# A change to a kernel

A Trainium2 kernel in Tile for eight cores. Each change is traced through the code before it is run; then its result is given, and at the end why.

## The inputs

From the reference program:

~~~python
D_MODEL = 1024
BATCH = 1
SEQ = 4096
DEPTH = 1
CHUNK = 64
N_MIXERS = 4
HEAD_DIM = 64
W_MIX = D_MODEL
N_HEADS = W_MIX // HEAD_DIM
N_KV_HEADS = 4
KV_W = N_KV_HEADS * HEAD_DIM
SWA_WINDOW = 128
SWA_PREV_CHUNKS = SWA_WINDOW // CHUNK - 1
CHUNK_PREV = 8
REL_CLIP = 128
CONV_WIDTH = 3
N_MEM = 256
MEM_HEADS = 4
MEM_HEAD_DIM = 128
MEM_W = MEM_HEADS * MEM_HEAD_DIM
BRANCH_W = W_MIX + MEM_W
DECAY_LORA = 64
ICLR_LORA = 64
RWKV_HEADS = N_HEADS
RWKV_HEAD_DIM = HEAD_DIM
GN_EPS = 64e-5
NORM_EPS = 1e-6
NEG_INF = -1e30
P_A = 3 * W_MIX
P_B = W_MIX + 2 * KV_W
P_C = 3 * W_MIX
P_D = 3 * W_MIX + DECAY_LORA + ICLR_LORA
P_MIX = (P_A, P_B, P_C, P_D)
kernel_name = 'interleaved_chunk_causal_hybrid_trunk'
_drawn_inputs = setup_float32
def setup_float32(seed: int = 0) -> dict:
    key = jax.random.key(0)
    ks = jax.random.split(key, 26)
    f32 = jnp.float32
    def nrm(k, shape, scale):
        return jax.random.normal(k, shape, f32) * scale
    n_a, n_b, n_c, n_d = _n_of(0), _n_of(1), _n_of(2), _n_of(3)
    extra = BRANCH_W + MEM_W
    return {
        'x': nrm(ks[0], (BATCH, SEQ, D_MODEL), 1.0),
        'mem': nrm(ks[1], (BATCH, N_MEM, D_MODEL), 1.0),
        'pre_norm': 1.0 + nrm(ks[2], (DEPTH, D_MODEL), 0.1),
        'post_norm': 1.0 + nrm(ks[3], (DEPTH, D_MODEL), 0.1),
        'mem_norm': 1.0 + nrm(ks[4], (DEPTH, D_MODEL), 0.1),
        'w_mem_kv': nrm(ks[5], (DEPTH, D_MODEL, 2 * MEM_W), D_MODEL ** -0.5),
        'w_out': nrm(ks[6], (DEPTH, BRANCH_W, D_MODEL), BRANCH_W ** -0.5),
        'w_in_a': nrm(ks[7], (n_a, D_MODEL, P_A + extra), D_MODEL ** -0.5),
        'conv_a': nrm(ks[8], (n_a, CONV_WIDTH, W_MIX), CONV_WIDTH ** -0.5),
        'w_in_b': nrm(ks[9], (n_b, D_MODEL, P_B + extra), D_MODEL ** -0.5),
        'sinks_b': nrm(ks[10], (n_b, N_HEADS), 1.0),
        'w_in_c': nrm(ks[11], (n_c, D_MODEL, P_C + extra), D_MODEL ** -0.5),
        'relbias_c': nrm(ks[12], (n_c, N_HEADS, 2 * REL_CLIP + 1), 0.5),
        'w_in_d': nrm(ks[13], (n_d, D_MODEL, P_D + extra), D_MODEL ** -0.5),
        'mu_d': jax.random.uniform(ks[14], (n_d, P_D), f32, 0.0, 1.0),
        'w0_d': jax.random.uniform(ks[15], (n_d, W_MIX), f32, -2.0, 4.0),
        'w2_d': nrm(ks[16], (n_d, DECAY_LORA, W_MIX), DECAY_LORA ** -0.5),
        'a0_d': nrm(ks[17], (n_d, W_MIX), 0.5),
        'a2_d': nrm(ks[18], (n_d, ICLR_LORA, W_MIX), ICLR_LORA ** -0.5),
        'kk_d': 0.85 + nrm(ks[19], (n_d, W_MIX), 0.1),
        'ka_d': 1.0 + nrm(ks[20], (n_d, W_MIX), 0.1),
        'rk_d': nrm(ks[21], (n_d, W_MIX), 0.1),
        'lnw_d': 1.0 + nrm(ks[22], (n_d, W_MIX), 0.1),
        'lnb_d': nrm(ks[23], (n_d, W_MIX), 0.02),
    }
def setup_float32(seed=0):
    import zlib
    import numpy as np
    out = dict(_drawn_inputs(seed))
    spreads = {}
    factors = {'mem_norm': 7.083}
    for name, (base, spread) in spreads.items():
        noise = np.random.default_rng([zlib.crc32(name.encode()), seed]).standard_normal(out[name].shape)
        drawn = base * np.exp(spread * noise) if base else spread * noise
        out[name] = __import__('jax').numpy.asarray(drawn.astype(out[name].dtype))
    for name, factor in factors.items():
        out[name] = (out[name] * factor).astype(out[name].dtype)
    return out
def setup_inputs():
    return {k: jnp.asarray(v).astype(jnp.bfloat16) for k, v in setup_float32(0).items()}
~~~

## The kernel

This version passes the check below.

~~~python
from contextlib import ExitStack
import numpy as np
import concourse.bass as bass
from concourse import mybir
from concourse.libnrt import PhysicalAddress, get_dma_mask_from_physical, logical_to_physical_core_id
from concourse.masks import make_identity
BF = mybir.dt.bfloat16
F32 = mybir.dt.float32
ACT = mybir.ActivationFunctionType
ALU = mybir.AluOpType
AX = mybir.AxisListType
ENG = mybir.EngineType
GROUPS = [list(range(8))]
def input_shard_spec():
    ranks = ("core_a", "core_b", "hbm")
    return {"x": (None, ranks, None), "mem": (None, ranks, None), "w_mem_kv": (None, None, ranks)}
def route_to_rank0(arm):
    base = arm.logical - arm.logical % 8
    phys = [logical_to_physical_core_id(base + r, arm.node_id_4) for r in range(8)]
    masks = [get_dma_mask_from_physical(phys[r], phys[0]) for r in range(8)]
    rank = arm.logical % 8
    counts = [bin(m).count("1") for m in masks]
    return rank, PhysicalAddress.from_phys(phys[0], node_id=arm.node_id_4), masks[rank], counts
def kernel(tc, ins, outs):
    nc = tc.nc
    out = outs[0][0]
    x = ins["x"][0]
    D, NK, TC = 1024, 8, 256
    w_in = ins["w_in_a"][0].rearrange("(p k) n -> p k n", p=128)
    w_out = ins["w_out"][0].rearrange("(k p) n -> p k n", p=128)
    w_kv = ins["w_mem_kv"][0].rearrange("(p k) n -> p k n", p=128)
    OFF = {"b": 0, "c": 1024, "u": 2048, "g": 3072, "q": 4608}
    SCALE = 128.0 ** -0.5
    EPS = 1e-6
    table = np.zeros((8, 128, 10), np.float32)
    for r in range(8):
        if r:
            table[r, :, r - 1] = 1
        table[r, :, 8 if r < 4 else 9] = 1
    rank_table = nc.inline_tensor(table.reshape(1024, 10), name="rank_table")
    with (
        tc.tile_pool(name="const", bufs=1) as const,
        tc.tile_pool(name="weights", bufs=1) as wpool,
        tc.tile_pool(name="acts", bufs=1) as acts,
        tc.tile_pool(name="work", bufs=2) as work,
        tc.tile_pool(name="small", bufs=4) as small,
        tc.tile_pool(name="psum", bufs=8, space=bass.MemoryType.PSUM) as psp,
    ):
        def bank(name, dtype=F32):
            return psp.tile([128, 512 if dtype == F32 else 1024], dtype, tag="ps", name=name)
        early = ExitStack()
        mpool = early.enter_context(tc.tile_pool(name="early", bufs=1))
        warm = mpool.tile([128, 128], BF, name="warm")
        nc.vector.memset(warm[:], 0.0)
        eps = const.tile([128, 1], F32, name="eps")
        nc.vector.memset(eps[:], EPS)
        gain = const.tile([128, 2, NK], BF, name="gain")
        root = const.tile([128, 1], F32, name="root")
        xt = [(mpool if t < 2 else acts).tile([128, D], BF, name=f"x{t}") for t in range(4)]
        few = mpool.tile([34, D], BF, name="few")
        mem_raw = mpool.tile([128, 32, NK], BF, name="mem_raw")
        halo_raw = mpool.tile([128, 2, NK], BF, name="halo_raw")
        prm = const.tile([24, 128], BF, name="prm")
        XCUT = 512
        nc.sync.dma_start(out=xt[2][:], in_=x[256:384, :])
        nc.scalar.dma_start(out=gain[:, 0, :], in_=ins["pre_norm"][0].rearrange("(p k) -> p k", p=128))
        nc.scalar.activation(root[:], eps[:], ACT.Sqrt)
        wt = {}
        def load_w(kind, j, load=nc.sync.dma_start):
            t = wpool.tile([128, NK, 256], BF, name=f"w_{kind}{j}")
            o = OFF[kind] + 256 * j
            load(out=t[:], in_=w_in[:, :, o : o + 256])
            wt[kind, j] = t
        def wblk(kind, i, k):
            return wt[kind, i // 2][:, k, (i % 2) * 128 : (i % 2) * 128 + 128]
        for kind, j in (("g", 0), ("g", 1), ("c", 0)):
            wt[kind, j] = wpool.tile([128, NK, 256], BF, name=f"w_{kind}{j}")
        def load_half(kind, j, k):
            o = OFF[kind] + 256 * j
            nc.sync.dma_start(out=wt[kind, j][:, k : k + 4, :], in_=w_in[:, k : k + 4, o : o + 256])
        nc.sync.dma_start(out=xt[3][:], in_=x[384:512, :])
        load_half("g", 0, 0)
        load_half("g", 0, 4)
        load_half("g", 1, 0)
        nc.sync.dma_start(out=few[0:32, :], in_=ins["mem"][0])
        nc.sync.dma_start(out=few[32:34, :], in_=x[254:256, :])
        nc.sync.dma_start(out=halo_raw[:], in_=x[254:256, :].rearrange("t (p k) -> p t k", p=128))
        load_half("g", 1, 4)
        load_half("c", 0, 0)
        load_half("c", 0, 4)
        nc.sync.dma_start(out=gain[:, 1, :], in_=ins["mem_norm"][0].rearrange("(p k) -> p k", p=128))
        nc.sync.dma_start(out=prm[:], in_=ins["conv_a"][0].rearrange("j (k p) -> (j k) p", p=128))
        for kind in "ub":
            load_w(kind, 0)
        for kind in "cub":
            load_w(kind, 1)
        for kind in "gcu":
            load_w(kind, 2)
        nc.sync.dma_start(out=mem_raw[:], in_=ins["mem"][0].rearrange("t (p k) -> p t k", p=128))
        load_w("b", 2)
        wkv = mpool.tile([128, NK, 128], BF, name="wkv")
        nc.sync.dma_start(out=wkv[:], in_=w_kv)
        pid = nc.sync.partition_id()
        sel = const.tile([128, 10], F32, name="sel")
        nc.sync.dma_start(out=sel[:], in_=rank_table[bass.ds(pid * 128, 128), :])
        def goes_after(inst, after, reason):
            tc.add_manual_dep(
                inst.ins, after.ins.name, mybir.DependencyInfo(mybir.DependencyClass.Sync, mybir.DependencyReason.DATA), reason=reason
            )
        def loader(after):
            def load(**kw):
                goes_after(nc.sync.dma_start(**kw), after, "the exchange goes first through the DMA queues")
            return load
        def middle_loads(load):
            load_w("q", 0, load)
            load_w("q", 1, load)
            load_w("g", 3, load)
            load_w("c", 3, load)
        xraw = [acts.tile([128, 64, NK], BF, name=f"xraw{j}") for j in range(2)]
        rsB1 = acts.tile([128, 128], F32, name="rsB1")
        wo = []
        gB = const.tile([128, D], BF, name="gB")
        gS = const.tile([128, 256], BF, name="gS")
        def late_loads(load):
            for kind in "ub":
                load_w(kind, 3, load)
            for j in (4, 5):
                load_w("g", j, load)
            load(out=xt[0][:], in_=x[0:128, :])
            load(out=xt[1][:], in_=x[128:256, :])
            for k in range(4):
                t = wpool.tile([128, 3, D], BF, name=f"wo{k}")
                load(out=t[:], in_=w_out[:, 3 * k : 3 * k + 3, :])
                wo.append(t)
            load(out=gB[:], in_=ins["post_norm"][0].partition_broadcast(128))
            for j in range(4):
                n = slice(32 * (j % 2), 32 * (j % 2) + 32)
                load(out=xraw[j // 2][:, n, :], in_=x[128 + 32 * j : 160 + 32 * j, :].rearrange("t (p k) -> p t k", p=128))
            for q in range(4):
                load(out=gS[32 * q : 32 * q + 32, :], in_=ins["post_norm"][0][256 * q : 256 * q + 256].partition_broadcast(32))
        nhalf = const.tile([128, 1], F32, name="nhalf")
        nc.vector.memset(nhalf[:], -0.5)
        ident = const.tile([128, 128], BF, name="ident")
        make_identity(nc, ident[:])
        prmT = const.tile([128, 40], F32, name="prmT")
        pair_sum = const.tile([128, 64], F32, name="pair_sum")
        nc.gpsimd.tensor_add(pair_sum[:], ident[:, 0:64], ident[:, 64:128])
        piece_sum = const.tile([128, 32], F32, name="piece_sum")
        nc.gpsimd.tensor_add(piece_sum[:], pair_sum[:, 0:32], pair_sum[:, 32:64])
        def rsqrt_pool(dst, ms, rows):
            me = small.tile([128, 1], F32, name="me")
            nc.gpsimd.tensor_scalar(me[:rows, :], ms, EPS, None, ALU.add)
            nc.gpsimd.tensor_tensor(dst, me[:rows, :], nhalf[:rows, :], ALU.pow)
        def squares_dve(xin, rows, cut):
            ms = small.tile([128, 3], F32, name="ms3")
            junkv = mpool.tile([128, D], BF, name="junkv", bufs=1)
            nc.vector.scalar_tensor_tensor(
                junkv[:rows, 0:cut], xin[:, 0:cut], 1.0 / 1024.0, xin[:, 0:cut], ALU.mult, ALU.mult, accum_out=ms[:rows, 1:2]
            )
            return ms
        def squares_act(ms, xin, rows, cut):
            junk = work.tile([128, D], BF, name="junk", bufs=1)
            nc.scalar.activation(junk[:rows, cut:], xin[:, cut:], ACT.Square, scale=1.0 / 32.0, accum_out=ms[:rows, 0:1])
        def root_of(ms, rows):
            nc.vector.tensor_scalar_add(ms[:rows, 2:3], ms[:rows, 1:2], EPS)
            sd = small.tile([128, 1], F32, name="sd")
            nc.scalar.activation(sd[:rows, :], ms[:rows, 0:1], ACT.Sqrt, bias=ms[:rows, 2:3])
            return sd
        def diagonal(rs, rows=128):
            dg = [work.tile([128, 128], BF, name="dg", bufs=6) for _ in range(2)]
            eye = ident[:rows, :rows]
            nc.vector.tensor_scalar_mul(dg[0][:rows, :rows], eye, rs[:rows, 0:1])
            nc.vector.scalar_tensor_tensor(dg[1][:rows, :rows], eye, rs[:rows, 0:1], dg[0][:rows, :rows], ALU.mult, ALU.subtract)
            return dg
        def spread(dg, rows=128):
            ps = bank("rs_ps")
            for j in range(2):
                nc.tensor.matmul(ps[:, 0:rows], ones[:rows, :], dg[j][:rows, :rows], start=j == 0, stop=j == 1)
            return ps
        def spread_sum(t, dg):
            nc.scalar.copy(rsB[:, 2 + 128 * t : 130 + 128 * t], spread(dg)[:, 0:128])
        def root_later(t):
            junk = work.tile([128, D], BF, name="junk", bufs=1)
            ms = small.tile([128, 1], F32, name="ms")
            square = nc.scalar.activation(junk[:], xt[t][:], ACT.Square, scale=1.0 / 32.0, accum_out=ms[:])
            goes_after(square, exps[2], "the tokens come late")
            rs = small.tile([128, 1], F32, name="rs")
            rsqrt_pool(rs[:], ms[:], 128)
            return rs
        def norm_later(t):
            rs = root_later(t)
            xn = work.tile([128, D], BF, name="xn", bufs=1)
            nc.vector.tensor_scalar_mul(xn[:], xt[t][:], rs[:, 0:1])
            return xn
        def to_channels(xn, dst):
            tp = bank("xT_ps", BF)
            tv = tp[:].rearrange("p (k r) -> p k r", k=NK)
            for k in range(NK):
                nc.tensor.transpose(tv[:, k, :], blocks(xn[:])[:, k, :], ident[:])
            nc.vector.tensor_tensor(dst, tv, prmT[:, 0:NK].unsqueeze(2).to_broadcast([128, NK, 128]), ALU.mult)
        def spread_later(dg):
            nc.scalar.copy(rsB1[:], spread(dg)[:, 0:128])
        def norm_raw(j):
            n = slice(64 * j, 64 * j + 64)
            for k in range(NK):
                nc.vector.scalar_tensor_tensor(
                    hT[1][:, k, 128 + n.start : 128 + n.stop], xraw[j][:, :, k], prmT[:, k : k + 1], rsB1[:, n], ALU.mult, ALU.mult
                )
        def blocks(xin):
            return xin.rearrange("t (p k) -> t k p", k=NK)
        def few_diagonal(sd):
            rs = small.tile([128, 1], F32, name="rs")
            nc.vector.reciprocal(rs[:34, :], sd[:34, :])
            return diagonal(rs, 34)
        def few_sum(dg):
            ps = spread(dg, 34)
            nc.scalar.copy(rsB[:, 0:2], ps[:, 32:34])
            return nc.scalar.copy(rsF[:], ps[:, 0:32])
        def gained(dst, raw, j, engine):
            n = raw.shape[1]
            g = prmT[:, NK * j : NK * j + NK].unsqueeze(2).to_broadcast([128, NK, n])
            engine.tensor_tensor(dst, raw.rearrange("p t k -> p k t"), g, ALU.mult)
        def mem_norm():
            gained(mem_g[:], mem_raw[:], 1, nc.gpsimd)
            scale = rsF[:].unsqueeze(1).to_broadcast([128, NK, 32])
            return nc.gpsimd.tensor_tensor(mem_mine[:].rearrange("p (k t) -> p k t", k=NK), mem_g[:], scale, ALU.mult)
        def raw_to_channels(xin):
            tps = [bank("xT_ps", BF) for _ in range(3)]
            for k in range(NK):
                tp, j = (tps[0], k) if k < 4 else (tps[1], k - 4) if k < 7 else (tps[2], 0)
                nc.tensor.transpose(tp[:, j * 128 : j * 128 + 128], blocks(xin[:])[:, k, :], ident[:])
            return tps
        def evacuate(tps, dst):
            g = prmT[:, 0:4].unsqueeze(2).to_broadcast([128, 4, 128])
            nc.vector.tensor_tensor(dst[:, 0:4, :], tps[0][:, 0:512].rearrange("p (k r) -> p k r", k=4), g, ALU.mult)
            for k in range(4, 7):
                nc.scalar.activation(dst[:, k, :], tps[1][:, (k - 4) * 128 : (k - 3) * 128], ACT.Copy, scale=prmT[:, k : k + 1])
            nc.vector.tensor_scalar_mul(dst[:, 7, :], tps[2][:, 0:128], prmT[:, 7:8])
        def gains(j):
            return nc.vector.tensor_copy(prmT[:, NK * j : NK * j + NK], gain[:, j, :])
        def conv_params():
            pt = bank("prmT_ps", BF)
            nc.tensor.transpose(pt[:, 0:24], prm[:], ident[0:24, 0:24])
            nc.vector.tensor_scalar_mul(prmT[:, 16:40], pt[:, 0:24], 0.5)
        hT = [acts.tile([128, NK, TC + 2], BF, name="hTA", tag="hTA"), acts.tile([128, NK, TC], BF, name="hTB")]
        zlast = acts.tile([128, 8, 2], BF, name="zlast")
        zall = acts.tile([128, 8, 16], BF, name="zall")
        zhalo = acts.tile([128, 8, 2], BF, name="zhalo")
        kv_sb = acts.tile([128, 256], BF, name="kv_sb")
        kv_all = acts.tile([128, 8, 256], BF, name="kv_all")
        cur = [slice(2, 258), slice(None)]
        def proj(kind, i, ch, cols=slice(None), ps=None, off=0, between=None, raw=False):
            h = (hR if raw else hT[ch])[:, :, cols]
            n = h.shape[2]
            if ps is None:
                ps = bank("pj")
            for k in range(NK):
                if between and k == NK // 2:
                    between()
                nc.tensor.matmul(ps[:, off : off + n], wblk(kind, i, k), h[:, k, :], start=k == 0, stop=k == NK - 1)
            return ps
        def silu2(g, roots_next=False):
            th = work.tile([128, TC], F32, name="th")
            nc.scalar.activation(th[:], g[:, :TC], ACT.Tanh, scale=0.5)
            if roots_next:
                nc.scalar.activation(root[:], th[:, 0:1], ACT.Sqrt, bias=eps[:, 0:1], scale=0.0)
            sg = work.tile([128, TC], BF, name="sg", bufs=6)
            nc.vector.scalar_tensor_tensor(sg[:], th[:], 1.0, g[:, :TC], ALU.add, ALU.mult)
            return sg
        def mix_block(i, ch, m, sg=None, gate_late=False, raw=False, relief=False, between=None):
            if sg is None and not gate_late:
                sg = silu2(proj("g", i, ch, cur[ch]))
                yield
            c = proj("c", i, ch, raw=raw, between=between)
            cs = work.tile([128, TC + 2], BF, name="cs")
            n = TC + 2 if ch == 0 else TC
            if raw:
                nc.vector.tensor_mul(cs[:], c[:, :n], rsB2[:])
            else:
                nc.scalar.copy(cs[:, :n], c[:, :n])
            yield
            u = proj("u", i, ch, raw=raw)
            z = work.tile([128, TC + 2], BF, name="z", bufs=3)
            nc.vector.tensor_mul(z[:, TC + 2 - n :], cs[:, :n], u[:, :n])
            if ch == 0:
                (nc.scalar.copy if relief else nc.vector.tensor_copy)(zlast[:, i, :], z[:, TC : TC + 2])
            else:
                nc.vector.tensor_copy(z[:, 0:2], zhalo[:, i, :])
            t1 = work.tile([128, TC], BF, name="t1")
            if relief:
                nc.scalar.activation(t1[:], z[:, 0:TC], ACT.Copy, scale=prmT[:, 16 + i : 17 + i])
            else:
                nc.vector.tensor_scalar_mul(t1[:], z[:, 0:TC], prmT[:, 16 + i : 17 + i])
            t2 = work.tile([128, TC], BF, name="t2")
            nc.vector.scalar_tensor_tensor(t2[:], z[:, 1 : TC + 1], prmT[:, 24 + i : 25 + i], t1[:], ALU.mult, ALU.add)
            t3 = work.tile([128, TC], BF, name="t3")
            nc.vector.scalar_tensor_tensor(t3[:], z[:, 2 : TC + 2], prmT[:, 32 + i : 33 + i], t2[:], ALU.mult, ALU.add)
            if gate_late:
                yield
                sg = silu2(proj("g", i, ch, cur[ch]), roots_next=ch == 1)
            t5 = work.tile([128, TC], BF, name="t5")
            nc.vector.tensor_mul(t5[:], t3[:], sg[:])
            yield
            b = proj("b", i, ch, cur[ch], raw=raw)
            nc.vector.tensor_mul(m[:, i, :], t5[:], b[:, :TC])
            yield
        def queries(ch, qT):
            for hd in range(4):
                q = proj("q", hd, ch, cur[ch])
                nc.scalar.activation(qT[:, hd, :], q[:, :TC], ACT.Copy, scale=SCALE)
                yield
        def gates(ch, sgs):
            for hd in range(4):
                sgs.append(silu2(proj("g", 8 + hd, ch, cur[ch])))
                yield
        def run(stages, fillers=()):
            fillers = list(fillers)
            for stage in stages:
                for _ in stage:
                    if fillers:
                        fillers.pop(0)()
            for f in fillers:
                f()
        exps = []
        def attention(qT, pT, m, sgs, extra={}):
            pns = {}
            def scores(t, pair):
                s = bank("s").rearrange("p (e c) -> p e c", e=2)
                for e in range(2):
                    hd = 2 * pair + e
                    nc.tensor.matmul(s[:, e, :], qT[:, hd, t * 128 : (t + 1) * 128], kv_all[:, hd, 0:256], start=True, stop=True)
                nm = small.tile([128, 2], F32, name="nm")
                nc.vector.reduce_max(nm[:], s, AX.X, negate=True)
                p = work.tile([128, 2, 256], BF, name="p")
                sm = small.tile([128, 2], F32, name="sm")
                for e in range(2):
                    last = nc.scalar.activation(p[:, e, :], s[:, e, :], ACT.Exp, bias=nm[:, e : e + 1], accum_out=sm[:, e : e + 1])
                exps.append(last)
                rc = small.tile([128, 2], F32, name="rc")
                nc.vector.reciprocal(rc[:], sm[:])
                pn = work.tile([128, 2, 256], BF, name="pn")
                for e in range(2):
                    nc.vector.tensor_scalar(pn[:, e, :], p[:, e, :], rc[:, e : e + 1], 0.5, ALU.mult, ALU.mult)
                pns[t, pair] = pn
            def transpose(t, pair):
                tp = bank("pT_ps", BF)
                pn = pns.pop((t, pair))
                for j in range(4):
                    nc.tensor.transpose(tp[:, j * 128 : (j + 1) * 128], pn[:, j // 2, (j % 2) * 128 : (j % 2) * 128 + 128], ident[:])
                nc.scalar.copy(pT[:, 4 * pair : 4 * pair + 4, t * 128 : (t + 1) * 128], tp[:, 0:512].rearrange("p (j c) -> p j c", j=4))
            def read(hd):
                o = bank("o")
                for mb in range(2):
                    nc.tensor.matmul(o[:, :TC], kv_all[:, 4 + hd, mb * 128 : (mb + 1) * 128], pT[:, 2 * hd + mb, :], start=mb == 0, stop=mb == 1)
                nc.vector.tensor_mul(m[:, 8 + hd, :], o[:, :TC], sgs[hd][:])
            def slot(*calls):
                def go():
                    for f, t, p in calls:
                        f(t, p)
                return go
            slots = [
                slot((scores, 0, 0)),
                slot(),
                slot((scores, 0, 1)),
                slot(),
                slot((transpose, 0, 0), (scores, 1, 0)),
                slot(),
                slot((transpose, 0, 1), (scores, 1, 1)),
                slot(),
                slot((transpose, 1, 0)),
                slot(),
                slot((transpose, 1, 1)),
                slot(),
            ]
            for i, f in extra.items():
                slots[i] = f
            return slots + [lambda hd=hd: read(hd) for hd in range(4)]
        def out_tile(m, t, xr, korder, o):
            ys, ms2 = [], small.tile([128, 2], F32, name="ms2")
            for hf in range(2):
                y = bank("y")
                for n, k in enumerate(korder):
                    nc.tensor.matmul(y[:], m[:, k, t * 128 : (t + 1) * 128], wo[k // 3][:, k % 3, hf * 512 : (hf + 1) * 512], start=n == 0, stop=n == 11)
                junk = work.tile([128, D], BF, name="junk", bufs=1)
                nc.scalar.activation(junk[:, :512], y[:], ACT.Square, scale=1.0 / 32.0, accum_out=ms2[:, hf : hf + 1])
                ys.append(y)
            ms = small.tile([128, 1], F32, name="ms")
            nc.vector.tensor_add(ms[:], ms2[:, 0:1], ms2[:, 1:2])
            rs = small.tile([128, 1], F32, name="rs")
            rsqrt_pool(rs[:], ms[:], 128)
            for hf in range(2):
                sl = slice(hf * 512, (hf + 1) * 512)
                tm = work.tile([128, 512], BF, name="tm")
                nc.vector.scalar_tensor_tensor(tm[:], ys[hf][:], rs[:, 0:1], gB[:, sl], ALU.mult, ALU.mult)
                nc.vector.tensor_add(o[:, sl], tm[:], xr[:, sl])
        NSUB = 8
        def sub_matmuls(m, s, y, lo, hi, ks):
            for k in ks:
                for q in range(4):
                    nc.tensor.matmul(
                        y[32 * q : 32 * q + 32, 0 : hi - lo],
                        m[:, k, 32 * s : 32 * s + 32],
                        wo[k // 3][:, k % 3, q * 256 + lo : q * 256 + hi],
                        start=k == 8,
                        stop=k == 7,
                        tile_position=(0, 32 * q),
                    )
        def sub_squares(y, lo, hi, ms, yg):
            junk = work.tile([128, D], BF, name="junk", bufs=1)
            nc.scalar.activation(junk[:, : hi - lo], y[:, 0 : hi - lo], ACT.Square, scale=1.0 / 32.0, accum_out=ms)
            nc.vector.tensor_mul(yg[:, lo:hi], y[:, 0 : hi - lo], gS[:, lo:hi])
        def out_subs(m):
            prev = None
            def settle(prev):
                s, ms, yg = prev
                tot = bank("ms_ps")
                for j in range(ms.shape[1]):
                    for q in range(4):
                        nc.tensor.matmul(
                            tot[32 * q : 32 * q + 32, 0:1],
                            piece_sum[:],
                            ms[:, j : j + 1],
                            start=j == 0,
                            stop=j == ms.shape[1] - 1,
                            tile_position=(0, 32 * q),
                        )
                sd = small.tile([128, 1], F32, name="sd")
                nc.scalar.activation(sd[:], tot[:, 0:1], ACT.Sqrt, bias=eps[:, 0:1])
                rs = small.tile([128, 1], F32, name="rs")
                nc.vector.reciprocal(rs[:], sd[:])
                o = work.tile([128, 256], BF, name="osub", bufs=NSUB)
                nc.vector.scalar_tensor_tensor(o[:], yg[:], rs[:, 0:1], xs[:, s, :], ALU.mult, ALU.add)
                return s, o
            for s in range(NSUB):
                last = s == NSUB - 1
                spans = [(0, 192), (192, 256)] if last else [(0, 256)]
                cut = 6 if last else 5
                yg = work.tile([128, 256], BF, name="yg", bufs=3)
                ms = small.tile([128, len(spans)], F32, name=f"msub{len(spans)}")
                for j, (lo, hi) in enumerate(spans):
                    y = bank("y")
                    if j == 0 and prev is not None:
                        sub_matmuls(m, s, y, lo, hi, KORDER[:cut])
                        yield settle(prev)
                        sub_matmuls(m, s, y, lo, hi, KORDER[cut:])
                    else:
                        sub_matmuls(m, s, y, lo, hi, KORDER)
                    sub_squares(y, lo, hi, ms[:, j : j + 1], yg)
                prev = (s, ms, yg)
            yield settle(prev)
        KORDER = [8, 9, 10, 11] + list(range(8))
        out_r = out.rearrange("(r t p) d -> p r t d", r=8, p=128)
        out_t = out.rearrange("(r t) d -> t r d", r=8)
        out_q = out.rearrange("t (q d) -> q t d", q=4)
        subs = []
        def exchange(cc, t):
            rv = recv[t]
            for arm in tc.SwitchCoreId([ENG.Pool, ENG.SP], n=256):
                rank, dst, mask, counts = route_to_rank0(arm)
                if rank == 0:
                    cc.wait_entry_barrier(synchronizes=[rv[:, 1:8, :]])
                    cc.wait_inc(cc.sems[t], sum(counts[1:]), acquire=[rv[:, 1:8, :]])
                    nc.sync.dma_start(out=out_r[:, :, 2 + t, :], in_=rv[:])
                else:
                    cc.remote_dma(
                        rv[:, rank, :], rv[:, 0, :], remote_sem=cc.sems[t], pid=dst.pnc, routing_id=dst.rid, dma_engine_mask=mask
                    )
        def exchange_sub(cc, s, o):
            p0 = 32 * (s % 4)
            rv = recv[s // 4][p0 : p0 + 32, :, :]
            t0 = 32 * s
            split = NSUB - 1
            near, far = (cc.sems[s], cc.sems[s]) if s < split else (cc.sems[2 * s - split], cc.sems[2 * s - split + 1])
            sent = cc.sems[NSUB + 1]
            subs.append(o)
            engines, store = ([ENG.Pool, ENG.SP], nc.sync) if s < split else ([ENG.Pool, ENG.SP, ENG.Activation], nc.scalar)
            for arm in tc.SwitchCoreId(engines, n=256):
                rank, dst, mask, counts = route_to_rank0(arm)
                if rank == 0:
                    cc.wait_entry_barrier(synchronizes=[rv])
                    store.dma_start(out=out_q[:, t0 : t0 + 32, :], in_=o[:])
                    for sem, lo, hi in [(near, 1, 8)] if s < split else [(near, 1, 4), (far, 4, 8)]:
                        cc.wait_inc(sem, sum(counts[lo:hi]), acquire=[rv[:, lo:hi, :]])
                        nc.sync.dma_start(out=out_t[t0 : t0 + 32, lo:hi, :], in_=rv[:, lo:hi, :])
                    continue
                sem = near if rank < 4 else far
                pieces = [
                    (
                        [bass.Src(o[32 * q : 32 * q + 32, :])],
                        [bass.Dst(rv[:, rank, q * 256 : q * 256 + 256], rid=dst.rid, pnc=dst.pnc, write_sem=sem.sem)],
                    )
                    for q in range(4)
                ]
                cc.remote_dma_fused([bass.RemoteDMATransfer(dma_engine_mask=mask, pieces=pieces)], local_sem=sent)
                if s == NSUB - 1:
                    cc.wait_inc(sent, NSUB * counts[rank], acquire_for_writing=[t[:] for t in subs], block_collective=True)
        mem_mine = mpool.tile([128, 256], BF, name="mem_mine")
        mem_all = mpool.tile([128, 8, 256], BF, name="mem_all")
        hR = mpool.tile([128, NK, TC + 2], BF, name="hR")
        rsB = mpool.tile([128, TC + 2], F32, name="rsB")
        rsB2 = mpool.tile([128, TC + 2], F32, name="rsB2")
        mem_g = mpool.tile([128, NK, 32], F32, name="mem_g")
        rsF = mpool.tile([128, 32], F32, name="rsF")
        ones = mpool.tile([128, 128], BF, name="ones")
        nc.gpsimd.memset(ones[:], 1.0)
        def raw_gate(i, t, ps, ks=range(NK), between=None):
            n = slice(128 * t, 128 * t + 128) if t is not None else slice(0, TC)
            for k in ks:
                if between and k == NK // 2:
                    between()
                nc.tensor.matmul(ps[:, n], wblk("g", i, k), hR[:, k, 2 + n.start : 2 + n.stop], start=k == 0, stop=k == NK - 1)
        def norm_some(ks):
            scale = rsB[:].unsqueeze(1).to_broadcast([128, ks.stop - ks.start, TC + 2])
            nc.gpsimd.tensor_tensor(hT[0][:, ks, :], hR[:, ks, :], scale, ALU.mult)
        def raw_gn(g):
            gn = mpool.tile([128, TC], F32, name="gn", bufs=4)
            nc.vector.tensor_mul(gn[:], g[:, :TC], rsB[:, 2:])
            return gn
        def raw_silu2(gn, scaled):
            sg = silu2(gn)
            if scaled:
                nc.vector.tensor_mul(sg[:], sg[:], rsB[:, 2:])
            return sg
        with tc.manual_schedule(engines={ENG.Activation, ENG.DVE, ENG.PE, ENG.Pool}):
            wps = bank("warm_ps")
            for _ in range(21):
                nc.tensor.matmul(wps[:, 0:128], warm[:], warm[:], start=True, stop=True)
            gains(0)
            ms2 = squares_dve(xt[2][:], 128, XCUT)
            squares_act(ms2, xt[2][:], 128, XCUT)
            tps2 = raw_to_channels(xt[2])
            evacuate(tps2, hR[:, :, 2:130])
            rs2 = small.tile([128, 1], F32, name="rs")
            me2 = small.tile([128, 1], F32, name="me")
            nc.gpsimd.tensor_scalar(me2[:], ms2[:, 0:1], ms2[:, 1:2], EPS, ALU.add, ALU.add)
            nc.gpsimd.tensor_tensor(rs2[:], me2[:], nhalf[:], ALU.pow)
            gained(hR[:, :, 0:2], halo_raw[:], 0, nc.gpsimd)
            tps3 = raw_to_channels(xt[3])
            evacuate(tps3, hR[:, :, 130:258])
            first = [bank("pj") for _ in range(4)]
            for ks in (range(0, 4), range(4, 8)):
                for i in range(2):
                    raw_gate(i, 0, first[i], ks)
            ms3 = squares_dve(xt[3][:], 128, 512)
            squares_act(ms3, xt[3][:], 128, 512)
            sd3 = root_of(ms3, 128)
            dg2 = diagonal(rs2)
            for i in range(2):
                raw_gate(i, 1, first[i])
            msf = squares_dve(few[:], 34, 512)
            squares_act(msf, few[:], 34, 512)
            spread_sum(0, dg2)
            rs3 = small.tile([128, 1], F32, name="rs")
            nc.vector.reciprocal(rs3[:], sd3[:])
            dg3 = diagonal(rs3)
            sdf = root_of(msf, 34)
            dgf = few_diagonal(sdf)
            raw_gate(2, None, first[2])
            raw_gate(3, None, first[3])
            spread_sum(1, dg3)
            nc.gpsimd.tensor_mul(rsB2[:, 2:], rsB[:, 2:], rsB[:, 2:])
            gns = [raw_gn(g) for g in first]
            sgs0 = [raw_silu2(gns[i], i < 2) for i in range(4)]
        m0 = acts.tile([128, 12, TC], BF, name="m", bufs=2)
        mem_k = mem_all[:].rearrange("p r (k t) -> p k r t", k=NK)
        kvT = mpool.tile([128, 256], BF, name="kvT")
        kvk = mpool.tile([128, 256], BF, name="kvk")
        def mem_proj():
            kps = bank("kv_ps")
            for k in range(NK):
                nc.tensor.matmul(kps[:, :256].rearrange("p (r t) -> p r t", r=8), wkv[:, k, :], mem_k[:, k], start=k == 0, stop=k == NK - 1)
            nc.scalar.copy(kvT[:], kps[:, :256])
        def mem_send():
            vps = bank("v_ps", BF)
            for mb in range(2):
                nc.tensor.transpose(vps[:, mb * 128 : (mb + 1) * 128], kvT[:, mb * 128 : (mb + 1) * 128], ident[:])
            nc.vector.tensor_scalar_mul(kvk[:], kvT[:], sel[:, 8:9])
            late_loads(loader(nc.vector.scalar_tensor_tensor(kv_sb[:], vps[:, :256], sel[:, 9:10], kvk[:], ALU.mult, ALU.add)))
        def nothing():
            pass
        def mem_exchange():
            middle_loads(loader(mem_norm()))
            with tc.collective(replica_groups=GROUPS, shared_outs=[mem_all[:]], sems=1) as cc:
                inc = cc.remote_dma_broadcast_einops(mem_all[:], mem_mine[:], remote_sem=cc.sems[0], repeat="R p f -> S p R f")
                cc.wait_inc(cc.sems[0], inc, acquire=[mem_all[:]])
        def few_scales():
            scales = few_sum(dgf)
            conv_params()
            goes_after(gains(1), scales, "the gain comes late")
            nc.gpsimd.tensor_mul(rsB2[:, 0:2], rsB[:, 0:2], rsB[:, 0:2])
            for k in range(0, NK, 4):
                norm_some(slice(k, k + 4))
        def together(*stages):
            stages = list(stages)
            while stages:
                for stage in list(stages):
                    if next(stage, stage) is stage:
                        stages.remove(stage)
                    else:
                        yield
        run(
            [together(*(mix_block(i, 0, m0, sgs0[i], raw=True, relief=True, between=(few_scales, None)[i]) for i in range(2)))] + [mix_block(i, 0, m0, sgs0[i], relief=True) for i in range(2, 4)],
            [nothing] * 6 + [mem_exchange],
        )
        q0 = acts.tile([128, 4, TC], BF, name="qT")
        run([mix_block(4, 0, m0), mix_block(5, 0, m0)], [nothing] * 5 + [mem_proj, mem_send])
        with tc.collective(replica_groups=GROUPS, shared_outs=[kv_all[:]], sems=1) as cc:
            inc = cc.remote_dma_broadcast_einops(kv_all[:], kv_sb[:], remote_sem=cc.sems[0], repeat="R p f -> S p R f")
            cc.wait_inc(cc.sems[0], inc, acquire=[kv_all[:]])
        run([queries(0, q0)])
        sg8 = []
        pT0 = acts.tile([128, 8, TC], BF, name="pT")
        later = []
        def roots():
            later.append(norm_later(0))
            later.append(diagonal(root_later(1)))
        run(
            [mix_block(6, 0, m0), gates(0, sg8), mix_block(7, 0, m0, gate_late=True)],
            attention(
                q0,
                pT0,
                m0,
                sg8,
                extra={7: roots},
            ),
        )
        early.close()
        late = ExitStack()
        lpool = late.enter_context(tc.tile_pool(name="late", bufs=1))
        recv = [lpool.tile([128, 8, D], BF, name=f"recv{t}") for t in range(2)]
        with tc.collective(replica_groups=GROUPS, shared_outs=[zall[:]], sems=1, stream="halo") as cc:
            inc = cc.remote_dma_broadcast_einops(
                zall[:], zlast[:].rearrange("p i j -> p (i j)"), remote_sem=cc.sems[0], repeat="R p f -> S p R f"
            )
            cc.wait_inc(cc.sems[0], inc, acquire=[zall[:]])
        with tc.collective(replica_groups=GROUPS, shared_outs=[r[:, 1:8, :] for r in recv], sems=2, stream="first") as cc:
            for t in range(2):
                out_tile(m0, t, xt[2 + t], list(range(7)) + [8, 9, 10, 11, 7], recv[t][:, 0, :])
                exchange(cc, t)
                if t == 0:
                    to_channels(later[0], hT[1][:, :, 0:128])
                    spread_later(later[1])
                norm_raw(t)
        m1 = acts.tile([128, 12, TC], BF, name="m", bufs=2)
        q1 = acts.tile([128, 4, TC], BF, name="qT")
        run([queries(1, q1)])
        xs = acts.tile([128, NSUB, 256], BF, name="xs", tag="hTA")
        x_s = x.rearrange("(s p) (q d) -> q p s d", p=32, q=4)
        for q in range(4):
            nc.sync.dma_start(out=xs[32 * q : 32 * q + 32, :, :], in_=x_s[q][:, 0:NSUB, :])
        zsel = work.tile([128, 16, 8], F32, name="zsel", bufs=1)
        nc.vector.tensor_tensor(
            zsel[:], zall[:].rearrange("p r f -> p f r"), sel[:, 0:8].unsqueeze(1).to_broadcast([128, 16, 8]), ALU.mult
        )
        zsum = small.tile([128, 16], F32, name="zsum")
        nc.vector.reduce_sum(zsum[:], zsel[:], AX.X)
        nc.vector.tensor_copy(zhalo[:].rearrange("p i j -> p (i j)"), zsum[:])
        sg8 = []
        pT1 = acts.tile([128, 8, TC], BF, name="pT")
        run(
            [mix_block(0, 1, m1), mix_block(1, 1, m1), gates(1, sg8), mix_block(2, 1, m1)],
            attention(q1, pT1, m1, sg8),
        )
        run([mix_block(i, 1, m1, gate_late=i == 7) for i in range(3, 8)])
        with tc.collective(replica_groups=GROUPS, shared_outs=[r[:] for r in recv], sems=NSUB + 2, stream="second") as cc:
            for s, o in out_subs(m1):
                exchange_sub(cc, s, o)
        late.close()
~~~

## The check

Each version is built for the chip and then run in the instruction-level simulator with its race detector on. The run must end, and the outputs must be finite and agree with the reference within bounds. A version can fail by a data race, a semaphore race, a deadlock, NaN or inf, wrong values, a read of memory that it has not written, or a refusal by the build. The simulator fills memory that was never written with NaN and refuses most reads of bytes that still belong to an earlier tile. Tile gives a tile its slot at its first write; tiles of one tag take their slots in the order in which the code first writes them, while other ready work may be reordered; a deadlock over slots is found when the kernel is built. The race detector takes semaphore waits and drains, with what follows from them, as order. Queue order serves between TensorE's matmuls and transposes, except in the row-tile case below; on another engine it does not order a compute instruction's write after an earlier compute instruction's read, whatever the distance. It also counts as data races, when nothing orders them, two engines on one PSUM bank and 32-partition quadrant, reads included; two matmuls from different row tiles of one tiling mode into one bank and quadrant; and two Pool instructions in which different Q7 cores both read or both write the same 16 partitions, the cores being counted from each operand's start partition. A wait on an engine's compute instruction covers its earlier compute instructions. Most reads of SBUF or PSUM bytes last written under another tensor's name are refused, padding included.

## Change 1, to the kernel above

~~~diff
--- before.py
+++ after.py
@@ -62,7 +62,8 @@
         halo_raw = mpool.tile([128, 2, NK], BF, name="halo_raw")
         prm = const.tile([24, 128], BF, name="prm")
         XCUT = 512
-        nc.sync.dma_start(out=xt[2][:], in_=x[256:384, :])
+        nc.sync.dma_start(out=xt[2][0:64, :], in_=x[256:320, :])
+        nc.scalar.dma_start(out=xt[2][64:128, :], in_=x[320:384, :])
         nc.scalar.dma_start(out=gain[:, 0, :], in_=ins["pre_norm"][0].rearrange("(p k) -> p k", p=128))
         nc.scalar.activation(root[:], eps[:], ACT.Sqrt)
         wt = {}
@@ -224,11 +225,13 @@
             gained(mem_g[:], mem_raw[:], 1, nc.gpsimd)
             scale = rsF[:].unsqueeze(1).to_broadcast([128, NK, 32])
             return nc.gpsimd.tensor_tensor(mem_mine[:].rearrange("p (k t) -> p k t", k=NK), mem_g[:], scale, ALU.mult)
-        def raw_to_channels(xin):
+        def raw_to_channels(xin, rows=128):
             tps = [bank("xT_ps", BF) for _ in range(3)]
-            for k in range(NK):
-                tp, j = (tps[0], k) if k < 4 else (tps[1], k - 4) if k < 7 else (tps[2], 0)
-                nc.tensor.transpose(tp[:, j * 128 : j * 128 + 128], blocks(xin[:])[:, k, :], ident[:])
+            for lo in range(0, 128, rows):
+                for k in range(NK):
+                    tp, j = (tps[0], k) if k < 4 else (tps[1], k - 4) if k < 7 else (tps[2], 0)
+                    n = slice(lo, lo + rows)
+                    nc.tensor.transpose(tp[:, j * 128 + lo : j * 128 + lo + rows], blocks(xin[n, :])[:, k, :], ident[n, n])
             return tps
         def evacuate(tps, dst):
             g = prmT[:, 0:4].unsqueeze(2).to_broadcast([128, 4, 128])
@@ -523,12 +526,12 @@
             return sg
         with tc.manual_schedule(engines={ENG.Activation, ENG.DVE, ENG.PE, ENG.Pool}):
             wps = bank("warm_ps")
-            for _ in range(21):
+            for _ in range(19):
                 nc.tensor.matmul(wps[:, 0:128], warm[:], warm[:], start=True, stop=True)
             gains(0)
             ms2 = squares_dve(xt[2][:], 128, XCUT)
             squares_act(ms2, xt[2][:], 128, XCUT)
-            tps2 = raw_to_channels(xt[2])
+            tps2 = raw_to_channels(xt[2], 64)
             evacuate(tps2, hR[:, :, 2:130])
             rs2 = small.tile([128, 1], F32, name="rs")
             me2 = small.tile([128, 1], F32, name="me")
~~~

### Trace

1. The diff, hunk by hunk.
 - The load of `xt[2]` becomes two DMAs: `xt[2][0:64, :]` on the sync queue and `xt[2][64:128, :]` on the scalar queue.
 - `raw_to_channels(xin, rows=128)` gains an outer loop over `lo`. It slices input partitions `n`, slices `ident[n, n]`, and writes `rows` columns of the bank at `j * 128 + lo`. It touches three PSUM banks of tag `ps`.
 - The warm loop goes from 21 to 19 matmuls into `warm_ps`.
 - The call for `xt[2]` passes 64. The call for `xt[3]` keeps 128.

2. The loads. Partitions 0..63 take `x[256:320]` and 64..127 take `x[320:384]`, so the union is the old `x[256:384]` in the same order. Do the readers wait for both? `squares_dve(xt[2][:], 128, XCUT)` and `squares_act` read all 128 partitions, so Tile's access history gives them both writes. The lo=0 transposes read only the first half and the lo=64 ones the second. Each writer uses the same tile name and lands before its reader by a generated semaphore. Both are plain copies from queues that may issue them. Nothing is wrong here.

3. The scalar queue. The new DMA stands before the gain load and before `nc.scalar.activation(root[:], eps[:], ACT.Sqrt)`. It waits on nothing on chip, since `xt[2]` is freshly made and no earlier accessor touches its partitions 64..127. No cycle can arise from it.

4. The warm loop. All warm matmuls use `start=True, stop=True` and nothing reads `wps`. Its memory was zeroed by `nc.vector.memset(warm[:], 0.0)`. Two fewer matmuls alter timing only, and the slot is still first written by this loop.

5. Shapes and coverage of the transposes with rows=64. `range(0, 128, 64)` gives lo = 0 and 64.
 - First trip, lo=0, k=0: input `xin[0:64]`, block k, is [64, 128]. Identity is `ident[0:64, 0:64]`. Output is `tps[0][:, 0:64]`, 128 partitions by 64 bf16.
 - Middle trips: lo=0, k=7 writes `tps[2][:, 0:64]`. lo=64, k=0 has input partitions 64..127, `ident[64:128, 64:128]`, which is a 64 by 64 identity, and output `tps[0][:, 64:128]`.
 - Last trip, lo=64, k=7 writes `tps[2][:, 64:128]`.
 
 So `tps[0]` columns 0..511, `tps[1]` 0..383 and `tps[2]` 0..127 are all written, exactly what `evacuate` reads. Values come out in the right place: column j*128+lo+r holds token lo+r.

6. Do the 2-byte transpose writes damage each other? The Trainium skill, in its PSUM page, states that such a transpose writes pairs as 4-byte words and that each element lands at its own address with unit step, even length and a 4-byte-aligned start. Offsets are multiples of 64 elements, or 128 bytes, and runs are 64 long. It also says such transposes overwrite and never accumulate, so clearing bits loses nothing here. The values are safe as far as this rule goes.

7. The `xt[3]` call with rows=128: one trip, lo=0, `n = slice(0, 128)`, the full identity and the same eight destinations as before the change. It behaves as the old loop did.

8. Where in the array do the two halves run? The Trainium skill, on TensorE, says the row tile follows from where the operands start in SBUF, at 0/32/64/96. The lo=0 transposes have contraction 64 starting at partition 0, so they are row tile 0 of a 64-row mode. The lo=64 transposes have contraction 64 starting at partition 64, so they are row tile 64 of the same mode. Both span 128 output columns of the array, so both write all four quadrants of their bank.

9. Do both row tiles meet in one bank and quadrant? The two trips over `lo` share the same `tps` list, made once ahead of the loop. `tps[0]` takes lo=0 at k=0..3 and then lo=64 at k=0..3. `tps[1]` and `tps[2]` are likewise shared. Each tile is [128, 1024] bf16, 2048 bytes, which is exactly one bank. Disjoint columns 0:64 and 64:128 do not help, as the collision is counted per bank and quadrant.

10. Is anything ordering the two sets? The PE instructions from lo=0, k=0 in `tps[0]` to lo=64, k=0 in `tps[0]` are the eight transposes of the first trip, issued in one queue. Queue order serves between TensorE instructions except across row tiles of one tiling mode in one bank and quadrant. Tile, for two TensorE instructions on one bank of one tile, gives queue order only and no semaphore. The lo=64 transposes do wait for the scalar-queue DMA, but that DMA depends on no TensorE instruction, so its completion does not imply that any lo=0 transpose has finished. `evacuate` reads only after both trips, so it inserts no engine wait between them. `tc.manual_schedule` fixes the order of issue, which is still queue order. For `tps[2]` the pair is the write of `[:, 0:64]` at k=7 and that of `[:, 64:128]` at k=7, with seven other transposes between them and no wait either. The PSUM page of the Trainium skill says that two TensorE writes from different row tiles of one tiling mode into one bank and quadrant raise a collision and that software must order them. No printed line does so. This is a data race on all three banks.

11. Did the passing code already have such a pair? `spread` with 34 rows starts at partition 0, into its own bank. `conv_params` uses 24 rows at partition 0, into its own bank. `sub_matmuls` varies `tile_position=(0, 32 * q)`, which are column tiles with a full 128-row contraction, in disjoint quadrants. None of these starts at row 64, so the pair is new with this change.

12. Would the build refuse it first? The operand shapes agree: input [64, 128], identity [64, 64], output [128, 64] in the input dtype. Input and identity start at the same partition, and a start of 64 is legal. Space is unchanged: three banks per call as before. No refusal is visible.

13. Weighing. Loads, coverage, values and slots hold. The fault is in `raw_to_channels(xt[2], 64)`: transposes from row tiles 0 and 64 write the same three banks across all quadrants with only queue order between them. The pair exists on every schedule, and the race detector counts it regardless of columns. The forecast is a data race in PSUM, met at the first transposes of the kernel.

Verdict before the run: it fails with a data race (chance of passing: 5 in 100).

### Result

The version failed with a data race.

~~~text
concourse.bass_interp.WorkerRaceCondition: Worker process crashed during simulation: 1 (exit code 1), 2 (exit code 1), 3 (exit code 1), 4 (exit code 1), 5 (exit code 1), 6 (exit code 1), 7 (exit code 1), 8 (exit code 1)
Worker 1 raised bass_rust.PsumBankConflict: PSUM bank conflict (core 0): PE WRITE(xT_ps_234) and the earlier PE WRITE(xT_ps_234) both use PSUM bank 7, partitions 0-31, and nothing orders them: the earlier instruction is PE instruction #46 and engine PE is only synchronized with PE instructions through #0. PSUM collision: two Tensor Engine matmuls from different row tiles (stationary operands at SBUF partitions 0 and 64, tiling mode 64x128) write the same PSUM bank quadrant (partitions 0-127 and 0-127) without ordering. The PE array runs different row tiles of one tiling mode concurrently; on t [cut]
Prior Instruction I-240 :  PE Matmult out=[dt.bfloat16@xT_ps_234_set+384:[[1024, 128], [1, 64]]] in=[dt.bfloat16@ident_180_set:[[128, 64], [1, 64]], dt.bfloat16@x2_123_set+3:[[1024, 64], [8, 128]]] start_tensor_calc=True stop_tensor_calc=True is_transpose=True tile_size=(64, 128) tile_position=(0, 0) ldweights=False  layer=timed_kernel
Current Instruction I-245 :  PE Matmult out=[dt.bfloat16@xT_ps_234_set+64:[[1024, 128], [1, 64]]] in=[dt.bfloat16@ident_180_set+8256:[[128, 64], [1, 64]], dt.bfloat16@x2_123_set+65536:[[1024, 64], [8, 128]]] start_tensor_calc=True stop_tensor_calc=True is_transpose=True tile_size=(64, 128) tile_position=(64, 0) ldweights=False  layer=timed_kernel
Prior Instruction Traceback:
File "kernel.py", line 534, in kernel
tps2 = raw_to_channels(xt[2], 64)
File "kernel.py", line 234, in raw_to_channels
nc.tensor.transpose(tp[:, j * 128 + lo : j * 128 + lo + rows], blocks(xin[n, :])[:, k, :], ident[n, n])
~~~

## Trying a fix

Steps 9 and 10 found this fault: I-240 at position (0, 0) and I-245 at (64, 0), both tile_size (64, 128), write xT_ps_234 in bank 7, unordered. Each half needs its own banks; separate tiles supply that without a TensorE wait, and `evacuate` must then take 64-column halves.

~~~diff
--- before.py
+++ after.py
@@ -226,18 +226,18 @@
             scale = rsF[:].unsqueeze(1).to_broadcast([128, NK, 32])
             return nc.gpsimd.tensor_tensor(mem_mine[:].rearrange("p (k t) -> p k t", k=NK), mem_g[:], scale, ALU.mult)
-        def raw_to_channels(xin, rows=128):
+        def raw_to_channels(xin, n=slice(0, 128)):
+            w = n.stop - n.start
             tps = [bank("xT_ps", BF) for _ in range(3)]
-            for lo in range(0, 128, rows):
-                for k in range(NK):
-                    tp, j = (tps[0], k) if k < 4 else (tps[1], k - 4) if k < 7 else (tps[2], 0)
-                    n = slice(lo, lo + rows)
-                    nc.tensor.transpose(tp[:, j * 128 + lo : j * 128 + lo + rows], blocks(xin[n, :])[:, k, :], ident[n, n])
+            for k in range(NK):
+                tp, j = (tps[0], k) if k < 4 else (tps[1], k - 4) if k < 7 else (tps[2], 0)
+                nc.tensor.transpose(tp[:, j * w : j * w + w], blocks(xin[n, :])[:, k, :], ident[n, n])
             return tps
         def evacuate(tps, dst):
-            g = prmT[:, 0:4].unsqueeze(2).to_broadcast([128, 4, 128])
-            nc.vector.tensor_tensor(dst[:, 0:4, :], tps[0][:, 0:512].rearrange("p (k r) -> p k r", k=4), g, ALU.mult)
+            w = dst.shape[2]
+            g = prmT[:, 0:4].unsqueeze(2).to_broadcast([128, 4, w])
+            nc.vector.tensor_tensor(dst[:, 0:4, :], tps[0][:, 0 : 4 * w].rearrange("p (k r) -> p k r", k=4), g, ALU.mult)
             for k in range(4, 7):
-                nc.scalar.activation(dst[:, k, :], tps[1][:, (k - 4) * 128 : (k - 3) * 128], ACT.Copy, scale=prmT[:, k : k + 1])
-            nc.vector.tensor_scalar_mul(dst[:, 7, :], tps[2][:, 0:128], prmT[:, 7:8])
+                nc.scalar.activation(dst[:, k, :], tps[1][:, (k - 4) * w : (k - 3) * w], ACT.Copy, scale=prmT[:, k : k + 1])
+            nc.vector.tensor_scalar_mul(dst[:, 7, :], tps[2][:, 0:w], prmT[:, 7:8])
         def gains(j):
             return nc.vector.tensor_copy(prmT[:, NK * j : NK * j + NK], gain[:, j, :])
@@ -532,6 +532,6 @@
             ms2 = squares_dve(xt[2][:], 128, XCUT)
             squares_act(ms2, xt[2][:], 128, XCUT)
-            tps2 = raw_to_channels(xt[2], 64)
-            evacuate(tps2, hR[:, :, 2:130])
+            for n in (slice(0, 64), slice(64, 128)):
+                evacuate(raw_to_channels(xt[2], n), hR[:, :, 2 + n.start : 2 + n.stop])
             rs2 = small.tile([128, 1], F32, name="rs")
             me2 = small.tile([128, 1], F32, name="me")
~~~

Row tiles 0 and 64 now write different PSUM tiles, so no live bank takes both; a reused bank is passed on only after its DVE or ScalarE readers. The new load is six banks for `xt[2]` plus `warm_ps`, seven of eight. The transposes of `xt[3]` then need slots that evacuations earlier in every queue release, so no deadlock is expected. The remaining risk is a fault in the shifted slots that the first one hid. Chance of passing: 86 in 100.

The patched version passed the check.

The run confirms that giving each half its own three banks is enough for the simulator; the patched version was not run on a chip. The patch cures the fault and keeps both half loads, the 64-row transposes and the 19 warm matmuls. It gives up three more PSUM banks and evacuates `xt[2]` in ten instructions instead of five.

## Why change 1 failed

The rule comes from the Trainium skill's PSUM page: two TensorE writes from different row tiles of one tiling mode must not meet unordered in one PSUM bank and quadrant. Before the change each transpose of `xt[2]` took all 128 partitions, so no second row tile existed.

On the chip the hazard is real: the page measured error 1004 at four or more fp32 columns. Whether this pair would overlap is unsettled, since the same page has matmuls start and complete in program order and four transposes stand between (not run).

The trace in hindsight. Steps 8 to 10 decided it, and they hold. Step 4 says that the memset zeroes the memory of `wps`; it zeroes the operand `warm`, which changes nothing for the verdict. Step 10 names first the k=0 pair of `tps[0]`; the message reports the earlier write at k=3, the last into that bank before the second half begins. The result settles that the start partition of the 64-row operands selects the row tile and that disjoint columns give no cover. The message shows only one bank; conflicts on `tps[1]` and `tps[2]` follow from the code but are not reported. The patched version passes with the halves in separate tiles, so neither the split load nor the 64-row transposes are at fault in themselves.

To carry over. When a transpose or matmul is split along its contraction partitions, check whether the pieces start at different row-tile partitions of one tiling mode and still write one PSUM bank and quadrant with no wait between them; disjoint columns and queue order do not separate them.
